# A change to a kernel

A Trainium2 kernel in Tile for eight cores. Each change is traced through the code before it is run; then its result is given, and at the end why.

## The inputs

From the reference program:

~~~python
D_MODEL = 1024
BATCH = 1
SEQ = 256
DEPTH = 1
MOBA_HEAD_DIM = 64
MOBA_HEADS = (D_MODEL // 2) // MOBA_HEAD_DIM
MOBA_WIDTH = MOBA_HEADS * MOBA_HEAD_DIM
MOBA_BLOCK = 256
MOBA_TOPK = 3
Q_BLOCK = 128
GLA_HEADS = 4
GLA_VAL_DIM = (D_MODEL // 2) // GLA_HEADS
GLA_KEY_DIM = GLA_VAL_DIM // 2
GLA_VWIDTH = GLA_HEADS * GLA_VAL_DIM
GLA_KWIDTH = GLA_HEADS * GLA_KEY_DIM
GLA_GATE_RANK = 16
GLA_GATE_TAU = 16.0
GLA_CHUNK = 64
MIX_WIDTH = MOBA_WIDTH + GLA_VWIDTH
IN_COLS = 3 * MOBA_WIDTH + 2 * GLA_KWIDTH + 2 * GLA_VWIDTH + GLA_GATE_RANK
D_FF = 256 * ((8 * D_MODEL // 3 + 255) // 256)
CONV_WIDTH = 3
ROPE_THETA = 10000.0
EPS = 1e-6
kernel_name = "hymba_moba_gla_convglu"
_drawn_inputs = setup_float32
def setup_float32(seed: int = 0) -> dict:
    key = jax.random.key(0)
    ks = jax.random.split(key, 16)
    f32 = jnp.float32
    D, L = D_MODEL, DEPTH
    nrm = lambda k, shape, fan: jax.random.normal(k, shape, f32) * (fan ** -0.5)
    return {
        "x": jax.random.normal(ks[0], (BATCH, SEQ, D), f32),
        "attn_norm_g": 1.0 + 0.02 * jax.random.normal(ks[1], (L, D), f32),
        "w_in": nrm(ks[2], (L, D, IN_COLS), D),
        "w_gate_up": nrm(ks[3], (L, GLA_GATE_RANK, GLA_KWIDTH), GLA_GATE_RANK),
        "b_gate": 0.1 * jax.random.normal(ks[4], (L, GLA_KWIDTH), f32),
        "gla_norm_g": 1.0 + 0.02 * jax.random.normal(ks[5], (L, GLA_HEADS, GLA_VAL_DIM), f32),
        "w_out": nrm(ks[6], (L, MIX_WIDTH, D), MIX_WIDTH),
        "ffn_norm_g": 1.0 + 0.02 * jax.random.normal(ks[7], (L, D), f32),
        "w_ffn_up": nrm(ks[8], (L, D, 2 * D_FF), D),
        "conv_w": nrm(ks[9], (L, CONV_WIDTH, 2 * D_FF), CONV_WIDTH),
        "conv_b": 0.02 * jax.random.normal(ks[10], (L, 2 * D_FF), f32),
        "w_ffn_down": nrm(ks[11], (L, D_FF, D), D_FF),
        "final_norm_g": 1.0 + 0.02 * jax.random.normal(ks[12], (D,), f32),
    }
def setup_float32(seed=0):
    import zlib
    import numpy as np
    out = dict(_drawn_inputs(seed))
    spreads = {}
    factors = {'attn_norm_g': 2.83,
     'b_gate': 3.184,
     'gla_norm_g': 6.462,
     'ffn_norm_g': 4.105,
     'conv_b': 4.192,
     'final_norm_g': 2.892}
    for name, (base, spread) in spreads.items():
        noise = np.random.default_rng([zlib.crc32(name.encode()), seed]).standard_normal(out[name].shape)
        drawn = base * np.exp(spread * noise) if base else spread * noise
        out[name] = __import__('jax').numpy.asarray(drawn.astype(out[name].dtype))
    for name, factor in factors.items():
        out[name] = (out[name] * factor).astype(out[name].dtype)
    return out
def setup_inputs():
    return {k: jnp.asarray(v).astype(jnp.bfloat16) for k, v in setup_float32(0).items()}
~~~

## The kernel

This version passes the check below.

~~~python
import contextlib
import numpy as np
import ml_dtypes
import concourse.bass as bass
from concourse import mybir
BF = mybir.dt.bfloat16
F32 = mybir.dt.float32
AF = mybir.ActivationFunctionType
OP = mybir.AluOpType
AX = mybir.AxisListType
RG = [list(range(8))]
S = 256
EPS = 1e-6
FT = [(0, 128), (128, 128), (256, 96)]
def input_shard_spec():
    ax = ("core_a", "core_b", "hbm")
    return {"w_out": (None, None, ax), "w_ffn_down": (None, ax, None)}
def _consts():
    bf = ml_dtypes.bfloat16
    p = np.arange(128)[:, None]
    n = np.arange(128)[None, :]
    dup = (p % 64 == n % 64).astype(np.float32)
    pos = np.arange(S, dtype=np.float64)[None, :]
    d = np.arange(128)[:, None] % 64
    inv = 1.0 / (10000.0 ** ((d % 32) / 32.0))
    ang = pos * inv
    cs = np.where(p < 64, np.cos(ang), np.where(d < 32, -np.sin(ang), np.sin(ang)))
    sel = [(4 * (p % 16) + q == np.arange(64)[None, :]).astype(np.float32) for q in range(4)]
    k = np.arange(64)
    blk = np.where(k[:, None] // 4 == k[None, :] // 4, 1.0 / 1024, 0.0).astype(np.float32)
    return (np.concatenate([dup, cs], 1).astype(bf),
            np.concatenate(sel, 1).astype(bf), blk)
def kernel(tc, ins, outs):
    nc = tc.nc
    dcs_np, sel_np, blk_np = _consts()
    dcs_d = nc.inline_tensor(dcs_np, name="c_dcs")
    sel_d = nc.inline_tensor(sel_np, name="c_sel")
    blk_d = nc.inline_tensor(blk_np, name="c_blk")
    pe, ve, ac, gp, sy = nc.tensor, nc.vector, nc.scalar, nc.gpsimd, nc.sync
    w_in = ins["w_in"][0].rearrange("(k p) c -> p k c", p=128)
    x_d = ins["x"][0]
    ET = mybir.EngineType
    with tc.sbuf_pool(name="sb", bufs=1) as P, tc.psum_pool(name="ps", bufs=1) as Q, \
            tc.manual_schedule(engines={ET.PE, ET.Activation, ET.DVE, ET.SP}), contextlib.ExitStack() as stack:
        def sb(shape, dt, name):
            return P.tile(shape, dt, name=name)
        def ps(shape, dt, name, bank):
            return Q.tile(shape, dt, name=name, tag=f"b{bank}")
        xin = [sb([128, 1024], BF, f"x{i}") for i in range(2)]
        prm = sb([8, 128], BF, "prm")
        dcs = sb([128, 384], BF, "dcs")
        wA = sb([128, 8, 16], BF, "wA")
        wB = sb([128, 8, 2, 64], BF, "wB")
        wD = sb([128, 8, 2, 128], BF, "wD")
        wC = sb([128, 8, 4, 64], BF, "wC")
        gup = sb([17, 64], BF, "gup")
        gB = sb([128, 64], BF, "gB")
        sy.dma_start(out=xin[0][:], in_=x_d[0:128, :])
        pid = sy.partition_id()
        o64 = pid * 64
        hh = pid // 2
        oth = (hh * 4 + 1 - pid) * 64
        ac.dma_start(out=prm[:], in_=ins["attn_norm_g"][0].rearrange("(k p) -> k p", p=128))
        ac.dma_start(out=xin[1][:], in_=x_d[128:256, :])
        ac.preload_act_table_set("natural_log_exp_and_others")
        sy.dma_start(out=wA[:], in_=w_in[:, :, 3072:3088])
        sy.dma_start(out=wB[:, :, 0, :], in_=w_in[:, :, bass.ds(hh * 64 + 1536, 64)])
        sy.dma_start(out=wB[:, :, 1, :], in_=w_in[:, :, bass.ds(hh * 64 + 1792, 64)])
        sy.dma_start(out=gup[0:16, :], in_=ins["w_gate_up"][0][:, bass.ds(hh * 64, 64)])
        sy.dma_start(out=gup[16:17, :], in_=ins["b_gate"][:, bass.ds(hh * 64, 64)])
        sy.dma_start(out=wD[:, :, 1, 0:64], in_=w_in[:, :, bass.ds(o64 + 512, 64)])
        sy.dma_start(out=dcs[:], in_=dcs_d[:])
        sy.dma_start(out=wD[:, :, 0, 0:64], in_=w_in[:, :, bass.ds(o64, 64)])
        sy.dma_start(out=wC[:, :, 0, :], in_=w_in[:, :, bass.ds(o64 + 2560, 64)])
        sy.dma_start(out=wC[:, :, 1, :], in_=w_in[:, :, bass.ds(o64 + 2048, 64)])
        sy.dma_start(out=wC[:, :, 2, :], in_=w_in[:, :, bass.ds(oth + 2048, 64)])
        sy.dma_start(out=wC[:, :, 3, :], in_=w_in[:, :, bass.ds(o64 + 1024, 64)])
        gcol = sb([128, 1], BF, "gcol")
        sy.dma_start(out=gB[:], in_=ins["gla_norm_g"].rearrange("o h d -> o (h d)")[0, bass.ds(o64, 64)].partition_broadcast(128))
        wO = sb([128, 8, 128], BF, "wO")
        wo_d = ins["w_out"][0].rearrange("(s r q) d -> s q r d", s=2, q=64)
        for s in range(2):
            sy.dma_start(out=wO[s * 64:(s + 1) * 64], in_=wo_d[s])
        sy.dma_start(out=gcol[:], in_=ins["ffn_norm_g"].rearrange("o d -> d o")[bass.ds(pid * 128, 128), :])
        cvr = sb([8, 352], BF, "cvr")
        sy.dma_start(out=cvr[0:6, :], in_=ins["conv_w"][0].rearrange("j (h c) -> (j h) c", h=2)[:, bass.ds(pid * 352, 352)])
        sy.dma_start(out=cvr[6:8, :], in_=ins["conv_b"].rearrange("o (h c) -> (o h) c", h=2)[:, bass.ds(pid * 352, 352)])
        wU = [sb([128, 4, 2, 352], BF, f"wU{k}") for k in range(2)]
        wu_d = ins["w_ffn_up"][0].rearrange("(k p) (h c) -> p k h c", p=128, h=2)
        def load_up(k, h):
            sy.dma_start(out=wU[k][:, :, h, :], in_=wu_d[:, k * 4:k * 4 + 4, h, bass.ds(pid * 352, 352)])
        load_up(0, 0)
        load_up(0, 1)
        load_up(1, 0)
        load_up(1, 1)
        wF = sb([128, 3, 1024], BF, "wF")
        wf_d = ins["w_ffn_down"][0]
        sel = sb([128, 256], BF, "sel")
        blk = sb([64, 64], F32, "blk")
        fg = sb([64, 256], BF, "fg")
        dup, cs = dcs[:, 0:128], dcs[:, 128:384]
        one = sb([128, 128], BF, "one")
        ve.memset(one[:], 1.0)
        wrm = sb([128, 512], BF, "wrm")
        ve.memset(wrm[:], 0.0)
        eps = sb([128, 1], F32, "eps")
        ve.memset(eps[:], EPS)
        inv1k = sb([128, 1], BF, "inv1k")
        ve.memset(inv1k[:], 1.0 / 1024)
        lr = sb([17, 256], BF, "lr")
        ve.memset(lr[:], 1.0)
        c18 = sb([128, 192], BF, "c18")
        ve.memset(c18[:], 0.125)
        ident = sb([128, 128], BF, "ident")
        U = sb([128, 128], BF, "U")
        Bm = sb([128, 128], BF, "Bm")
        Dm = sb([128, 128], BF, "Dm")
        mneg = sb([128, 128], BF, "mneg")
        kh = sb([128, 4, 256], BF, "kh")
        msk = sb([128, 2, 192], BF, "msk")
        hs = [sb([128, 2, 258], BF, f"hs{t}") for t in range(3)]
        xz = [sb([128, 8, 16, 4], BF, f"xz{a}") for a in range(2)]
        xsl = sb([128, 2, 128], BF, "xsl")
        cR = sb([128, 256], F32, "cR")
        R = sb([128, 256], F32, "R")
        gp.affine_select(ident[:], one[:], [[1, 128]], OP.is_equal, 0.0, base=0, channel_multiplier=-1)
        gp.affine_select(U[:], one[:], [[1, 128]], OP.is_ge, 0.0, base=0, channel_multiplier=-1)
        gp.affine_select(Bm[:], one[:], [[32, 4], [0, 32]], OP.is_ge, 0.0, base=15, channel_multiplier=-1)
        gp.tensor_tensor(Dm[:], U[:], Bm[:], OP.subtract)
        gp.affine_select(mneg[:], wrm[:, 0:128], [[-1, 128]], OP.is_ge, -1e30, base=0, channel_multiplier=1)
        for h in range(4):
            ve.memset(kh[:, h], 0.0)
        gp.tensor_copy(wD[:, :, 1, 64:96], wD[:, :, 1, 32:64])
        gp.tensor_copy(wD[:, :, 1, 96:128], wD[:, :, 1, 0:32])
        gp.tensor_copy(wD[:, :, 0, 64:96], wD[:, :, 0, 32:64])
        gp.tensor_copy(wD[:, :, 0, 96:128], wD[:, :, 0, 0:32])
        for r in range(2):
            gp.affine_select(msk[:, r, 0:128], c18[:, 0:128], [[64, 4], [1, 32]], OP.is_ge, 0.0, base=32 * r,
                             channel_multiplier=-1)
            gp.affine_select(msk[:, r, 128:192], c18[:, 0:64], [[64, 2], [1, 32]], OP.is_ge, 0.0, base=32 * r,
                             channel_multiplier=-1)
        def warm(n, bank):
            w = ps([128, 512], F32, f"wm{nc.next_id()}", bank)
            for _ in range(n):
                pe.matmul(w[:], lhsT=wrm[:, 0:128], rhs=wrm[:], start=True, stop=True)
        warm(5, 5)
        ss = sb([128, 2], F32, "ss")
        rs = sb([128, 2], F32, "rs")
        junk = sb([128, 1024], BF, "junk")
        xT = sb([128, 8, 256], BF, "xT")
        gat = sb([128, 8], F32, "gat")
        pg = ps([128, 8], BF, "pg", 7)
        pxT = [[ps([128, 4, 128], BF, f"pxT{i}{b}", ((0, 1), (3, 4))[i][b]) for b in range(2)] for i in range(2)]
        def tr(i, k):
            pe.transpose(pxT[i][k // 4][:, k % 4, :], xin[i][:, k * 128:(k + 1) * 128], ident[:])
        def ev(i, b):
            ve.tensor_tensor(xT[:, 4 * b:4 * b + 4, i * 128:(i + 1) * 128], pxT[i][b][:],
                             gat[:, 4 * b:4 * b + 4].unsqueeze(2).to_broadcast([128, 4, 128]), OP.mult)
        pe.transpose(pg[:], prm[0:8, :], ident[0:8, 0:8])
        ve.tensor_copy(gat[:], pg[:])
        for i in range(2):
            for k in range(8):
                tr(i, k)
            ac.activation(junk[:], xin[i][:], AF.Square, accum_out=ss[:, i:i + 1])
        ev(0, 0)
        ev(0, 1)
        ev(1, 0)
        ev(1, 1)
        lms = sb([128, 2], F32, "lms")
        nrs = sb([128, 2], F32, "nrs")
        ac.activation(lms[:], ss[:], AF.Ln, bias=eps[:], scale=1.0 / 1024)
        ac.activation(rs[:], lms[:], AF.Exp, scale=-0.5)
        rdg = sb([128, 2, 128], BF, "rdg")
        R_p = ps([128, 256], F32, "R_p", 7)
        for i in range(2):
            ac.activation(rdg[:, i, :], ident[:], AF.Copy, scale=rs[:, i:i + 1])
        lz = ps([16, 256], F32, "lz", 2)
        def lzm(i, ks):
            for k in ks:
                pe.matmul(lz[:, i * 128:(i + 1) * 128], lhsT=wA[:, k, :], rhs=xT[:, k, i * 128:(i + 1) * 128],
                          start=(k == 0), stop=(k == 7))
        lzm(0, range(8))
        lzm(1, range(4))
        for i in range(2):
            pe.matmul(R_p[:, i * 128:(i + 1) * 128], lhsT=one[:], rhs=rdg[:, i, :], start=True, stop=True)
        lzm(1, range(4, 8))
        ac.copy(R[:], R_p[:])
        ve.tensor_tensor(lr[0:16, :], lz[:], R[0:16, :], OP.mult)
        qk = [ps([128, 256], F32, f"qk{s}", (2, 4)[s]) for s in range(2)]
        def proj(s, ks):
            for k in ks:
                pe.matmul(qk[s][:], lhsT=wD[:, k, s, :], rhs=xT[:, k, :], start=(k == 0), stop=(k == 7))
        gqk = ps([128, 256], F32, "gqk", 3)
        def gproj(ks):
            for k in ks:
                pe.matmul(gqk[:], lhsT=wB[:, k].rearrange("p s c -> p (s c)"), rhs=xT[:, k, :], start=(k == 0), stop=(k == 7))
        za = sb([128, 2, 64], F32, "za")
        q2 = sb([128, 256], BF, "q2")
        k2 = sb([128, 256], BF, "k2")
        kr = sb([128, 256], BF, "kr")
        ls = sb([128, 2, 2, 64], BF, "ls")
        gqs = sb([128, 256], BF, "gqs")
        rf = sb([128, 4], F32, "rf")
        qx = sb([128, 256], BF, "qx")
        kx = sb([128, 4, 256], BF, "kx")
        qh = sb([128, 256], BF, "qh")
        mx = sb([128, 2], F32, "mx")
        sm = sb([128, 2], F32, "sm")
        pr = sb([128, 384], BF, "pr")
        vn = sb([128, 2, 192], BF, "vn")
        ex = sb([128, 2, 64], F32, "ex")
        gs = sb([128, 2, 64], F32, "gs")
        AT = sb([128, 6, 2, 32], BF, "AT")
        ATf = AT[:].rearrange("p j r t -> p (j r t)")
        osq = sb([128, 2, 128], BF, "osq")
        ors = sb([128, 2], F32, "ors")
        yn = sb([128, 2, 128], BF, "yn")
        yT = sb([128, 256], BF, "yT")
        pt = sb([128, 384], BF, "pt")
        hv = [slice(i * 128, (i + 1) * 128) for i in range(2)]
        gproj(range(5))
        zn = ps([128, 2, 64], F32, "zn", 7)
        for i in range(2):
            pe.matmul(zn[:, i, :], lhsT=lr[:, i * 128:(i + 1) * 128], rhs=gup[:], start=True, stop=True)
        gproj(range(5, 8))
        ve.tensor_tensor(cR[:], cs, R[:], OP.mult)
        ac.activation(za[:], zn[:], AF.Abs)
        ac.activation(za[:], za[:], AF.Exp, scale=-1.0)
        ac.activation(za[:], za[:], AF.Ln, bias=1.0)
        ve.tensor_tensor(gqs[:], gqk[:], R[:], OP.mult)
        ve.tensor_scalar(nrs[:], rs[:], -1.0, None, OP.mult)
        ve.tensor_scalar(lms[:], lms[:], -0.5, None, OP.mult)
        proj(1, range(5))
        gd = [ps([128, 256], F32, f"gd{s}", (0, 6)[s]) for s in range(2)]
        for s in (0, 1):
            hs_ = slice(64 * s, 64 * s + 64)
            pe.matmul(gd[s][:], lhsT=dup[hs_, :], rhs=gqs[hs_, :], start=True, stop=True)
        proj(1, range(5, 8))
        for i in range(2):
            ve.scalar_tensor_tensor(ls[:, i], zn[:, i].unsqueeze(1).to_broadcast([128, 2, 64]), 0.0,
                                    za[:, i].unsqueeze(1).to_broadcast([128, 2, 64]), OP.min, OP.subtract)
        ve.tensor_tensor(k2[:], qk[1][:], cR[:], OP.mult)
        proj(0, range(3))
        G = ps([128, 2, 256], F32, "G", 1)
        l0, l1 = [ls[:, i].rearrange("p c d -> p (c d)") for i in range(2)]
        pe.matmul(G[:, 0, 0:128], lhsT=l0, rhs=U[:], start=True, stop=True)
        pe.matmul(G[:, 0, 128:256], lhsT=l0, rhs=one[:], start=True, stop=False)
        pe.matmul(G[:, 0, 128:256], lhsT=l1, rhs=U[:], start=False, stop=True)
        pe.matmul(G[:, 1, 0:128], lhsT=l0, rhs=Dm[:], start=True, stop=True)
        pe.matmul(G[:, 1, 128:256], lhsT=l1, rhs=Dm[:], start=True, stop=True)
        proj(0, range(3, 6))
        kd = ps([128, 256], F32, "kd", 5)
        pe.matmul(kd[:], lhsT=dup, rhs=k2[:], start=True, stop=True)
        proj(0, range(6, 8))
        G4 = G[:, 0].rearrange("p (j r t) -> p j r t", j=4, r=2)
        for r in range(2):
            lo = slice(64 * r, 64 * r + 64)
            ac.activation(rf[lo, :], G4[lo, :, r, 15], AF.Copy, scale=1.0 / 16)
        ac.activation(qx[:], G[:, 1], AF.Exp, scale=1.0 / 16)
        def kexp(j):
            n = 64 * (j + 1)
            ac.activation(kx[:, j, 0:n], G[:, 0, 0:n], AF.Exp, bias=rf[:, j:j + 1], scale=-1.0 / 16)
        def khat(j):
            n = 64 * (j + 1)
            ve.tensor_tensor(kh[:, j, 0:n], gd[1][:, 0:n], kx[:, j, 0:n], OP.mult)
        sc = [ps([128, 128 * (i + 1)], F32, f"sc{i}", (4, 2)[i]) for i in range(2)]
        def smax(i):
            ve.tensor_reduce(mx[:, i:i + 1], sc[i][:], AX.X, OP.max)
            ve.tensor_scalar(mx[:, i:i + 1], mx[:, i:i + 1], -0.125, None, OP.mult)
        def sexp(i):
            ac.activation(pr[:, 128 * i:128 * (2 * i + 1)], sc[i][:], AF.Exp, bias=mx[:, i:i + 1], scale=0.125,
                          accum_out=sm[:, i:i + 1])
        vr_p = [ps([128, 256], F32, f"vr_p{i}", (7, 0)[i]) for i in range(2)]
        def vproj(i, ks=range(8)):
            for k in ks:
                pe.matmul(vr_p[i][:], lhsT=xT[:, k, i * 128:(i + 1) * 128],
                          rhs=wC[:, k].rearrange("p s c -> p (s c)"), start=(k == 0), stop=(k == 7))
        pA = [ps([128, 192], F32, f"pA{r}", (3, 5)[r]) for r in range(2)]
        def gscore(jc):
            for j, c in jc:
                for r in range(2):
                    lo = slice(64 * r, 64 * r + 64)
                    b = 2 * j + r
                    pe.matmul(pA[r][:, c * 32:(c + 1) * 32], lhsT=kh[lo, j, 128 * (c // 4):128 * (c // 4) + 128],
                              rhs=qh[lo, b * 32:(b + 1) * 32], start=True, stop=True)
        def amask(c0, c1):
            for r in range(2):
                ve.tensor_tensor(AT[:, c0:c1, r, :], pA[r][:, c0 * 32:c1 * 32].rearrange("p (j t) -> p j t", t=32),
                                 msk[:, r, c0 * 32:c1 * 32].rearrange("p (j t) -> p j t", t=32), OP.mult)
        def gateexp(i):
            ac.activation(ex[:, i], vr_p[i][:, 0:64], AF.Exp, scale=nrs[:, i:i + 1])
        def gates(i):
            ve.tensor_tensor(gs[:, i], vr_p[i][:, 0:64], gB[:], OP.mult)
        def vals(i):
            ac.activation(vn[:, i], vr_p[i][:, 64:256], AF.Copy, scale=rs[:, i:i + 1])
        def sig(i):
            ac.activation(ex[:, i], ex[:, i], AF.Ln, bias=1.0)
            ac.activation(ex[:, i], ex[:, i], AF.Exp, scale=-1.0)
            gp.tensor_tensor(gs[:, i], gs[:, i], ex[:, i], OP.mult)
        oy = [ps([128, 192], F32, f"oy{i}", (1, 2)[i]) for i in range(2)]
        def onorm(i):
            ac.activation(osq[:, i], oy[i][:, 0:128], AF.Square, accum_out=ors[:, i:i + 1])
            ac.activation(ors[:, i:i + 1], ors[:, i:i + 1], AF.Ln, bias=eps[:], scale=1.0 / 128)
            ac.activation(ors[:, i:i + 1], ors[:, i:i + 1], AF.Exp, bias=lms[:, i:i + 1], scale=-0.5)
        def ynat(i):
            ve.scalar_tensor_tensor(yn[:, i, 64:128], oy[i][:, 0:64], ors[:, i:i + 1], gs[:, i], OP.mult, OP.mult)
        def ymoba(i):
            ve.tensor_scalar(yn[:, i, 0:64], oy[i][:, 128:192], sm[:, i:i + 1], None, OP.mult)
        kexp(0)
        kexp(1)
        ac.copy(kr[:], kd[:])
        ve.tensor_tensor(qh[:], gd[0][:], qx[:], OP.mult)
        khat(0)
        khat(1)
        ve.tensor_tensor(q2[:], qk[0][:], cR[:], OP.mult)
        kexp(2)
        kexp(3)
        vproj(0)
        vals(0)
        gates(0)
        gscore(((0, 0), (1, 1)))
        pe.matmul(sc[0][:], lhsT=ident[:], rhs=mneg[:], start=True, stop=False)
        pe.matmul(sc[0][:], lhsT=q2[:, 0:128], rhs=kr[:, 0:128], start=False, stop=True)
        pe.matmul(sc[1][:, 128:256], lhsT=ident[:], rhs=mneg[:], start=True, stop=False)
        pe.matmul(sc[1][:, 128:256], lhsT=q2[:, 128:256], rhs=kr[:, 128:256], start=False, stop=True)
        pe.matmul(sc[1][:, 0:128], lhsT=q2[:, 128:256], rhs=kr[:, 0:128], start=True, stop=True)
        amask(0, 2)
        khat(2)
        smax(0)
        gateexp(0)
        vproj(1, range(4))
        sexp(0)
        pe.matmul(oy[0][:, 0:128], lhsT=ATf[:, 0:128], rhs=vn[:, 0, 0:128], start=True, stop=True)
        vproj(1, range(4, 8))
        khat(3)
        vals(1)
        gates(1)
        smax(1)
        sig(0)
        gscore(((2, 2), (2, 4), (3, 3), (3, 5)))
        pt_p = ps([128, 384], BF, "pt_p", 4)
        pe.transpose(pt_p[:, 0:128], pr[:, 0:128], ident[:])
        onorm(0)
        ve.tensor_copy(pt[:, 0:128], pt_p[:, 0:128])
        sexp(1)
        amask(2, 6)
        pe.matmul(oy[0][:, 128:192], lhsT=pt[:, 0:128], rhs=vn[:, 0, 128:192], start=True, stop=True)
        gateexp(1)
        ve.reciprocal(sm[:], sm[:])
        ymoba(0)
        ynat(0)
        yTp = ps([128, 256], BF, "yTp", 6)
        pe.transpose(yTp[:, hv[0]], yn[:, 0], ident[:])
        for b in (1, 2):
            pe.transpose(pt_p[:, b * 128:(b + 1) * 128], pr[:, b * 128:(b + 1) * 128], ident[:])
        pe.matmul(oy[1][:, 0:128], lhsT=ATf[:, 128:256], rhs=vn[:, 0, 0:128], start=True, stop=False)
        pe.matmul(oy[1][:, 0:128], lhsT=ATf[:, 256:384], rhs=vn[:, 1, 0:128], start=False, stop=True)
        ve.tensor_copy(yT[:, hv[0]], yTp[:, hv[0]])
        ve.tensor_copy(pt[:, 128:384], pt_p[:, 128:384])
        onorm(1)
        sig(1)
        warm(2, 7)
        pe.matmul(oy[1][:, 128:192], lhsT=pt[:, 128:256], rhs=vn[:, 0, 128:192], start=True, stop=False)
        pe.matmul(oy[1][:, 128:192], lhsT=pt[:, 256:384], rhs=vn[:, 1, 128:192], start=False, stop=True)
        ymoba(1)
        ynat(1)
        pe.transpose(yTp[:, hv[1]], yn[:, 1], ident[:])
        ve.tensor_copy(yT[:, hv[1]], yTp[:, hv[1]])
        gpid = gp.partition_id()
        for i in range(2):
            gp.tensor_copy(xsl[:, i, :], xin[i][:, bass.ds(gpid * 128, 128)])
        for t in range(3):
            gp.memset(hs[t][:, :, 0:2], 0.0)
        for a in range(2):
            gp.memset(xz[a][:], 0.0)
        gcf = sb([128, 1], F32, "gcf")
        Y = sb([128, 8, 256], BF, "Y")
        X1 = sb([128, 8, 256], BF, "X1")
        SS = sb([128, 8, 2], F32, "SS")
        xr = sb([128, 8, 32], BF, "xr")
        drs = [sb([128, 1024], BF, f"drecv{a}") for a in range(2)]
        FGs = [sb([64, 8, 256], BF, f"FG{a}") for a in range(2)]
        cc = stack.enter_context(tc.collective(
            replica_groups=RG, shared_outs=[t[:] for t in (Y, X1, SS, xr, *drs, *FGs)], sems=10))
        def send(i, out, in_, **kw):
            n = cc.remote_dma_broadcast_einops(out, in_, remote_sem=cc.sems[i], **kw)
            cc.wait_inc(cc.sems[i], n, acquire=[out])
        for i in range(2):
            send((0, 9)[i], Y[:, :, hv[i]], yT[:, hv[i]], repeat="R p f -> S p R f")
        ve.tensor_copy(gcf[:], gcol[:])
        cvT = sb([128, 3, 8], F32, "cvT")
        cvp = ps([128, 3, 8], BF, "cvp", 7)
        for t, (c0, cn) in enumerate(FT):
            pe.transpose(cvp[0:cn, t, :], cvr[:, c0:c0 + cn], ident[0:8, 0:8])
        ve.tensor_copy(cvT[:, 0:2, :], cvp[:, 0:2, :])
        ve.tensor_copy(cvT[0:96, 2, :], cvp[0:96, 2, :])
        def cv(t, j, h):
            cn = FT[t][1]
            return cvT[0:cn, t, j * 2 + h:j * 2 + h + 1]
        dg = [None] + [sb([FT[t][1], 2, 3, FT[t][1]], BF, f"dg{t}") for t in (1, 2)]
        for h in range(2):
            for j in range(3):
                ve.tensor_scalar(dg[1][:, h, j, :], ident[:], cv(1, j, h), None, OP.mult)
                ac.activation(dg[2][:, h, j, :], ident[0:96, 0:96], AF.Copy, scale=cv(2, j, h))
        x1p = [ps([128, 128], F32, f"x1p{i}", (5, 3)[i]) for i in range(2)]
        x1g = sb([128, 256], BF, "x1g")
        sqs = sb([128, 256], BF, "sqs")
        x1o = sb([128, 256], BF, "x1o")
        ssp = ps([128, 2], F32, "ssp", 4)
        sso = sb([128, 2], F32, "sso")
        for i in range(2):
            pe.matmul(x1p[i][:], lhsT=xsl[:, i, :], rhs=ident[:], start=True, stop=False)
        warm(2, 0)
        for i in range(2):
            for r in range(8):
                pe.matmul(x1p[i][:], lhsT=wO[:, r, :], rhs=Y[:, r, hv[i]], start=False, stop=(r == 7))
            if i == 0:
                warm(2, 0)
        for i in range(2):
            ve.tensor_scalar(x1g[:, hv[i]], x1p[i][:], gcf[:], None, OP.mult)
            ac.activation(sqs[:, hv[i]], x1p[i][:], AF.Square)
        for i in range(2):
            ac.copy(x1o[:, hv[i]], x1p[i][:])
        for i in range(2):
            pe.matmul(ssp[:, i:i + 1], lhsT=sqs[:, hv[i]], rhs=inv1k[:], start=True, stop=True)
        warm(3, 0)
        ve.tensor_copy(sso[:], ssp[:])
        for i in range(2):
            send(1 + i, X1[:, :, hv[i]], x1g[:, hv[i]], repeat="R p f -> S p R f")
        send(3, SS[:], sso[:], repeat="R p f -> S p R f")
        send(4, xr[:], x1o[:], rearrange="R d (S t) -> S d R t", sizes=dict(t=32))
        tot = sb([128, 2], F32, "tot")
        ve.memset(wF[0:1, :, 0:1], 0.0)
        for t, (c0, cn) in enumerate(FT):
            sy.dma_start(out=wF[0:cn, t, :], in_=wf_d[c0:c0 + cn, :])
        sy.dma_start(out=sel[:], in_=sel_d[:])
        sy.dma_start(out=blk[:], in_=blk_d[:])
        sy.dma_start(out=fg[:], in_=ins["final_norm_g"].rearrange("(q j) -> q j", q=4).partition_broadcast(16))
        hT = [sb([128, 256], BF, f"hT{t}") for t in range(3)]
        hps = [ps([128, 2, 256], F32, f"hp{t}", t) for t in range(3)]
        def up(t, lo, n, hs_=(0, 1), ks=range(8)):
            c0, cn = FT[t]
            for h in hs_:
                for k in ks:
                    pe.matmul(hps[t][0:cn, h, lo:lo + n], lhsT=wU[k // 4][:, k % 4, h, c0:c0 + cn], rhs=X1[:, k, lo:lo + n],
                              start=(k == 0), stop=(k == 7))
        up(0, 0, 128)
        up(1, 0, 128)
        up(0, 128, 128)
        ve.tensor_reduce(tot[:], SS[:].rearrange("p r i -> p i r"), AX.X, OP.add)
        ac.activation(tot[:], tot[:], AF.Ln, bias=eps[:])
        ac.activation(tot[:], tot[:], AF.Exp, scale=-0.5)
        rd2 = sb([128, 2, 128], BF, "rd2")
        rbp = ps([128, 256], F32, "rbp", 7)
        for i in range(2):
            ve.tensor_scalar(rd2[:, i, :], ident[:], tot[:, i:i + 1], None, OP.mult)
            pe.matmul(rbp[:, i * 128:(i + 1) * 128], lhsT=one[:], rhs=rd2[:, i, :], start=True, stop=True)
        ac.preload_act_table_set("silu_and_others")
        rb = sb([128, 256], F32, "rb")
        ve.tensor_copy(rb[:], rbp[:])
        up(1, 128, 128)
        up(2, 0, 256)
        def scale(t):
            cn = FT[t][1]
            ve.tensor_tensor(hs[t][0:cn, :, 2:258], hps[t][0:cn], rb[0:cn].unsqueeze(1).to_broadcast([cn, 2, 256]), OP.mult)
        gts = [sb([128, 256], BF, f"gt{t}") for t in range(3)]
        def silu(t, g, vbias):
            cn = FT[t][1]
            ac.activation(gts[t][0:cn, :], g, AF.Silu, bias=cv(t, 3, 0) if vbias else 0.0)
        def gate(t, v, vbias):
            cn = FT[t][1]
            v4, g4 = [y.rearrange("p (s a t) -> p s a t", a=2, t=16) for y in (v, gts[t][0:cn, :])]
            for a in range(2):
                o = hT[t][0:cn, a * 128:(a + 1) * 128].rearrange("p (s t) -> p s t", t=16)
                if vbias:
                    ve.scalar_tensor_tensor(o, v4[:, :, a, :], cv(t, 3, 1), g4[:, :, a, :], OP.add, OP.mult)
                else:
                    ve.tensor_tensor(o, v4[:, :, a, :], g4[:, :, a, :], OP.mult)
        cvb = [sb([128, 2, 256], BF, "cv0")]
        def tap2(t, h):
            cn = FT[t][1]
            ac.activation(cvb[t][0:cn, h, :], hs[t][0:cn, h, 2:258], AF.Identity, bias=cv(t, 3, h), scale=cv(t, 2, h))
        def taps(t, h, js=(1, 0)):
            cn = FT[t][1]
            c = cvb[t][0:cn, h, :]
            for j in js:
                ve.scalar_tensor_tensor(c, hs[t][0:cn, h, j:j + 256], cv(t, j, h), c, OP.mult, OP.add)
        scale(0)
        tap2(0, 0)
        tap2(0, 1)
        scale(1)
        taps(0, 0)
        silu(0, cvb[0][:, 0, :], False)
        taps(0, 1, (1,))
        scale(2)
        taps(0, 1, (0,))
        gate(0, cvb[0][:, 1, :], False)
        hc = [None] + [ps([128, 2, 256], F32, f"hc{t}", (7, 0)[t - 1]) for t in (1, 2)]
        def conv_pe(t):
            cn = FT[t][1]
            for h in range(2):
                for j in range(3):
                    pe.matmul(hc[t][0:cn, h, :], lhsT=dg[t][:, h, j, :], rhs=hs[t][0:cn, h, j:j + 256], start=(j == 0), stop=(j == 2))
        dps = [[ps([128, 512], F32, f"dp{a}{h}", ((3, 4), (5, 6))[a][h]) for h in range(2)] for a in range(2)]
        def down(t, a):
            cn = FT[t][1]
            for h in range(2):
                pe.matmul(dps[a][h][:], lhsT=hT[t][0:cn, a * 128:(a + 1) * 128], rhs=wF[0:cn, t, h * 512:(h + 1) * 512],
                          start=(t == 0), stop=(t == 2))
        conv_pe(1)
        silu(1, hc[1][:, 0, :], True)
        gate(1, hc[1][:, 1, :], True)
        conv_pe(2)
        silu(2, hc[2][0:96, 0, :], True)
        ac.preload_act_table_set("natural_log_exp_and_others")
        gate(2, hc[2][0:96, 1, :], True)
        for t in range(3):
            for a in range(2):
                down(t, a)
        fin = [ps([64, 256], F32, f"fin{a}", 1 + a) for a in range(2)]
        for a in range(2):
            for q in range(4):
                gp.tensor_copy(xz[a][:, 2 * q:2 * q + 2, :, q], xr[:, 2 * q:2 * q + 2, 16 * a:16 * a + 16])
            for r in range(8):
                pe.matmul(fin[a][:, (r % 2) * 128:(r % 2) * 128 + 128], lhsT=xz[a][:, r].rearrange("p t q -> p (t q)"),
                          rhs=ident[:], start=(r == 0), stop=False)
        od = outs[0][0].rearrange("(s a t) (q j) -> a (t q) s j", s=8, a=2, q=4)
        for a in range(2):
            ds_ = sb([128, 1024], BF, f"dsend{a}")
            ve.tensor_copy(ds_[:, 0:512], dps[a][0][:])
            ac.copy(ds_[:, 512:1024], dps[a][1][:])
            send(5 + a, drs[a][:], ds_[:], rearrange="R (S t) d -> S (R t) d", sizes=dict(t=16))
        fs = [sb([64, 1], F32, f"fs{a}") for a in range(2)]
        fr = [sb([64, 1], F32, f"fr{a}") for a in range(2)]
        ft = [ps([64, 1], F32, f"ft{a}", (7, 0)[a]) for a in range(2)]
        for a in range(2):
            for q in range(4):
                pe.matmul(fin[a][:], lhsT=sel[:, q * 64:(q + 1) * 64], rhs=drs[a][:, q * 256:(q + 1) * 256], start=False, stop=(q == 3))
            if a == 1:
                pe.matmul(ft[0][:], lhsT=blk[:], rhs=fs[0][:], start=True, stop=True)
                ac.activation(fr[0][:], ft[0][:], AF.Ln, bias=eps[0:64])
                ac.activation(fr[0][:], fr[0][:], AF.Exp, scale=-0.5)
            fj = sb([64, 256], BF, f"fj{a}")
            ac.activation(fj[:], fin[a][:], AF.Square, accum_out=fs[a][:])
        for a in range(2):
            if a == 1:
                pe.matmul(ft[a][:], lhsT=blk[:], rhs=fs[a][:], start=True, stop=True)
                ac.activation(fr[a][:], ft[a][:], AF.Ln, bias=eps[0:64])
                ac.activation(fr[a][:], fr[a][:], AF.Exp, scale=-0.5)
            fo = sb([64, 256], BF, f"fo{a}")
            ve.scalar_tensor_tensor(fo[:], fin[a][:], fr[a][:], fg[:], OP.mult, OP.mult)
            send(7 + a, FGs[a][:], fo[:], repeat="R p f -> S p R f")
            sy.dma_start(out=od[a], in_=FGs[a][:])
~~~

## The check

Each version is built for the chip and then run in the instruction-level simulator with its race detector on. The run must end, and the outputs must be finite and agree with the reference within bounds. A version can fail by a data race, a semaphore race, a deadlock, NaN or inf, wrong values, a read of memory that it has not written, or a refusal by the build. The simulator fills memory that was never written with NaN and refuses most reads of bytes that still belong to an earlier tile. Tile gives a tile its slot at its first write; tiles of one tag take their slots in the order in which the code first writes them, while other ready work may be reordered; a deadlock over slots is found when the kernel is built.

## Change 1, to the kernel above

~~~diff
--- before.py
+++ after.py
@@ -127,7 +127,7 @@
         gp.affine_select(U[:], one[:], [[1, 128]], OP.is_ge, 0.0, base=0, channel_multiplier=-1)
         gp.affine_select(Bm[:], one[:], [[32, 4], [0, 32]], OP.is_ge, 0.0, base=15, channel_multiplier=-1)
         gp.tensor_tensor(Dm[:], U[:], Bm[:], OP.subtract)
-        gp.affine_select(mneg[:], wrm[:, 0:128], [[-1, 128]], OP.is_ge, -1e30, base=0, channel_multiplier=1)
+        gp.affine_select(mneg[:], wrm[:, 0:128], [[-1, 128]], OP.is_ge, 1e30, base=0, channel_multiplier=1)
         for h in range(4):
             ve.memset(kh[:, h], 0.0)
         gp.tensor_copy(wD[:, :, 1, 64:96], wD[:, :, 1, 32:64])
@@ -170,10 +170,9 @@
         nrs = sb([128, 2], F32, "nrs")
         ac.activation(lms[:], ss[:], AF.Ln, bias=eps[:], scale=1.0 / 1024)
         ac.activation(rs[:], lms[:], AF.Exp, scale=-0.5)
-        rdg = sb([128, 2, 128], BF, "rdg")
+        rs16 = sb([128, 2], BF, "rs16")
+        ac.activation(rs16[:], lms[:], AF.Exp, scale=-0.5)
         R_p = ps([128, 256], F32, "R_p", 7)
-        for i in range(2):
-            ac.activation(rdg[:, i, :], ident[:], AF.Copy, scale=rs[:, i:i + 1])
         lz = ps([16, 256], F32, "lz", 2)
         def lzm(i, ks):
             for k in ks:
@@ -182,7 +181,7 @@
         lzm(0, range(8))
         lzm(1, range(4))
         for i in range(2):
-            pe.matmul(R_p[:, i * 128:(i + 1) * 128], lhsT=one[:], rhs=rdg[:, i, :], start=True, stop=True)
+            pe.matmul(R_p[:, i * 128:(i + 1) * 128], lhsT=rs16[:, i:i + 1].to_broadcast([128, 128]), rhs=ident[:], start=True, stop=True)
         lzm(1, range(4, 8))
         ac.copy(R[:], R_p[:])
         ve.tensor_tensor(lr[0:16, :], lz[:], R[0:16, :], OP.mult)
@@ -240,7 +239,6 @@
             ve.scalar_tensor_tensor(ls[:, i], zn[:, i].unsqueeze(1).to_broadcast([128, 2, 64]), 0.0,
                                     za[:, i].unsqueeze(1).to_broadcast([128, 2, 64]), OP.min, OP.subtract)
         ve.tensor_tensor(k2[:], qk[1][:], cR[:], OP.mult)
-        proj(0, range(3))
         G = ps([128, 2, 256], F32, "G", 1)
         l0, l1 = [ls[:, i].rearrange("p c d -> p (c d)") for i in range(2)]
         pe.matmul(G[:, 0, 0:128], lhsT=l0, rhs=U[:], start=True, stop=True)
@@ -248,10 +246,10 @@
         pe.matmul(G[:, 0, 128:256], lhsT=l1, rhs=U[:], start=False, stop=True)
         pe.matmul(G[:, 1, 0:128], lhsT=l0, rhs=Dm[:], start=True, stop=True)
         pe.matmul(G[:, 1, 128:256], lhsT=l1, rhs=Dm[:], start=True, stop=True)
-        proj(0, range(3, 6))
+        proj(0, range(4))
         kd = ps([128, 256], F32, "kd", 5)
         pe.matmul(kd[:], lhsT=dup, rhs=k2[:], start=True, stop=True)
-        proj(0, range(6, 8))
+        proj(0, range(4, 8))
         G4 = G[:, 0].rearrange("p (j r t) -> p j r t", j=4, r=2)
         for r in range(2):
             lo = slice(64 * r, 64 * r + 64)
@@ -265,10 +263,9 @@
             ve.tensor_tensor(kh[:, j, 0:n], gd[1][:, 0:n], kx[:, j, 0:n], OP.mult)
         sc = [ps([128, 128 * (i + 1)], F32, f"sc{i}", (4, 2)[i]) for i in range(2)]
         def smax(i):
-            ve.tensor_reduce(mx[:, i:i + 1], sc[i][:], AX.X, OP.max)
-            ve.tensor_scalar(mx[:, i:i + 1], mx[:, i:i + 1], -0.125, None, OP.mult)
+            ve.tensor_reduce(mx[:, i:i + 1], sc[i][:], AX.X, OP.min)
         def sexp(i):
-            ac.activation(pr[:, 128 * i:128 * (2 * i + 1)], sc[i][:], AF.Exp, bias=mx[:, i:i + 1], scale=0.125,
+            ac.activation(pr[:, 128 * i:128 * (2 * i + 1)], sc[i][:], AF.Exp, bias=mx[:, i:i + 1], scale=-1.0,
                           accum_out=sm[:, i:i + 1])
         vr_p = [ps([128, 256], F32, f"vr_p{i}", (7, 0)[i]) for i in range(2)]
         def vproj(i, ks=range(8)):
@@ -293,9 +290,7 @@
             ve.tensor_tensor(gs[:, i], vr_p[i][:, 0:64], gB[:], OP.mult)
         def vals(i):
             ac.activation(vn[:, i], vr_p[i][:, 64:256], AF.Copy, scale=rs[:, i:i + 1])
-        def sig(i):
-            ac.activation(ex[:, i], ex[:, i], AF.Ln, bias=1.0)
-            ac.activation(ex[:, i], ex[:, i], AF.Exp, scale=-1.0)
+        def gmul(i):
             gp.tensor_tensor(gs[:, i], gs[:, i], ex[:, i], OP.mult)
         oy = [ps([128, 192], F32, f"oy{i}", (1, 2)[i]) for i in range(2)]
         def onorm(i):
@@ -312,58 +307,61 @@
         ve.tensor_tensor(qh[:], gd[0][:], qx[:], OP.mult)
         khat(0)
         khat(1)
-        ve.tensor_tensor(q2[:], qk[0][:], cR[:], OP.mult)
+        ve.scalar_tensor_tensor(q2[:], qk[0][:], -0.125, cR[:], OP.mult, OP.mult)
         kexp(2)
         kexp(3)
         vproj(0)
-        vals(0)
-        gates(0)
         gscore(((0, 0), (1, 1)))
         pe.matmul(sc[0][:], lhsT=ident[:], rhs=mneg[:], start=True, stop=False)
         pe.matmul(sc[0][:], lhsT=q2[:, 0:128], rhs=kr[:, 0:128], start=False, stop=True)
         pe.matmul(sc[1][:, 128:256], lhsT=ident[:], rhs=mneg[:], start=True, stop=False)
         pe.matmul(sc[1][:, 128:256], lhsT=q2[:, 128:256], rhs=kr[:, 128:256], start=False, stop=True)
         pe.matmul(sc[1][:, 0:128], lhsT=q2[:, 128:256], rhs=kr[:, 0:128], start=True, stop=True)
+        vals(0)
+        gateexp(0)
+        khat(2)
         amask(0, 2)
-        khat(2)
         smax(0)
-        gateexp(0)
-        vproj(1, range(4))
+        khat(3)
+        smax(1)
+        vproj(1, range(2))
+        pe.matmul(oy[0][:, 0:128], lhsT=ATf[:, 0:128], rhs=vn[:, 0, 0:128], start=True, stop=True)
+        vproj(1, range(2, 8))
+        gscore(((2, 2), (2, 4), (3, 3), (3, 5)))
+        pt_p = ps([128, 128], BF, "pt_p", 6)
+        pt_q = ps([128, 256], BF, "pt_q", 4)
         sexp(0)
-        pe.matmul(oy[0][:, 0:128], lhsT=ATf[:, 0:128], rhs=vn[:, 0, 0:128], start=True, stop=True)
-        vproj(1, range(4, 8))
-        khat(3)
+        sexp(1)
+        pe.transpose(pt_p[:], pr[:, 0:128], ident[:])
+        gates(0)
+        ve.tensor_copy(pt[:, 0:128], pt_p[:])
+        amask(2, 6)
         vals(1)
+        gateexp(1)
+        onorm(0)
+        pe.matmul(oy[0][:, 128:192], lhsT=pt[:, 0:128], rhs=vn[:, 0, 128:192], start=True, stop=True)
+        for b in (1, 2):
+            pe.transpose(pt_q[:, (b - 1) * 128:b * 128], pr[:, b * 128:(b + 1) * 128], ident[:])
+        pe.matmul(oy[1][:, 0:128], lhsT=ATf[:, 128:256], rhs=vn[:, 0, 0:128], start=True, stop=False)
+        pe.matmul(oy[1][:, 0:128], lhsT=ATf[:, 256:384], rhs=vn[:, 1, 0:128], start=False, stop=True)
+        ve.reciprocal(sm[:], sm[:])
         gates(1)
-        smax(1)
-        sig(0)
-        gscore(((2, 2), (2, 4), (3, 3), (3, 5)))
-        pt_p = ps([128, 384], BF, "pt_p", 4)
-        pe.transpose(pt_p[:, 0:128], pr[:, 0:128], ident[:])
-        onorm(0)
-        ve.tensor_copy(pt[:, 0:128], pt_p[:, 0:128])
-        sexp(1)
-        amask(2, 6)
-        pe.matmul(oy[0][:, 128:192], lhsT=pt[:, 0:128], rhs=vn[:, 0, 128:192], start=True, stop=True)
-        gateexp(1)
-        ve.reciprocal(sm[:], sm[:])
+        ac.activation(ex[:], ex[:], AF.Ln, bias=1.0)
+        ac.activation(ex[:], ex[:], AF.Exp, scale=-1.0)
+        gmul(0)
+        gmul(1)
         ymoba(0)
+        ve.tensor_copy(pt[:, 128:384], pt_q[:])
         ynat(0)
+        pe.matmul(oy[1][:, 128:192], lhsT=pt[:, 128:256], rhs=vn[:, 0, 128:192], start=True, stop=False)
+        pe.matmul(oy[1][:, 128:192], lhsT=pt[:, 256:384], rhs=vn[:, 1, 128:192], start=False, stop=True)
+        onorm(1)
         yTp = ps([128, 256], BF, "yTp", 6)
         pe.transpose(yTp[:, hv[0]], yn[:, 0], ident[:])
-        for b in (1, 2):
-            pe.transpose(pt_p[:, b * 128:(b + 1) * 128], pr[:, b * 128:(b + 1) * 128], ident[:])
-        pe.matmul(oy[1][:, 0:128], lhsT=ATf[:, 128:256], rhs=vn[:, 0, 0:128], start=True, stop=False)
-        pe.matmul(oy[1][:, 0:128], lhsT=ATf[:, 256:384], rhs=vn[:, 1, 0:128], start=False, stop=True)
         ve.tensor_copy(yT[:, hv[0]], yTp[:, hv[0]])
-        ve.tensor_copy(pt[:, 128:384], pt_p[:, 128:384])
-        onorm(1)
-        sig(1)
-        warm(2, 7)
-        pe.matmul(oy[1][:, 128:192], lhsT=pt[:, 128:256], rhs=vn[:, 0, 128:192], start=True, stop=False)
-        pe.matmul(oy[1][:, 128:192], lhsT=pt[:, 256:384], rhs=vn[:, 1, 128:192], start=False, stop=True)
         ymoba(1)
         ynat(1)
+        warm(2, 7)
         pe.transpose(yTp[:, hv[1]], yn[:, 1], ident[:])
         ve.tensor_copy(yT[:, hv[1]], yTp[:, hv[1]])
         gpid = gp.partition_id()
@@ -449,12 +447,11 @@
         up(0, 128, 128)
         ve.tensor_reduce(tot[:], SS[:].rearrange("p r i -> p i r"), AX.X, OP.add)
         ac.activation(tot[:], tot[:], AF.Ln, bias=eps[:])
-        ac.activation(tot[:], tot[:], AF.Exp, scale=-0.5)
-        rd2 = sb([128, 2, 128], BF, "rd2")
+        tot16 = sb([128, 2], BF, "tot16")
+        ac.activation(tot16[:], tot[:], AF.Exp, scale=-0.5)
         rbp = ps([128, 256], F32, "rbp", 7)
         for i in range(2):
-            ve.tensor_scalar(rd2[:, i, :], ident[:], tot[:, i:i + 1], None, OP.mult)
-            pe.matmul(rbp[:, i * 128:(i + 1) * 128], lhsT=one[:], rhs=rd2[:, i, :], start=True, stop=True)
+            pe.matmul(rbp[:, i * 128:(i + 1) * 128], lhsT=tot16[:, i:i + 1].to_broadcast([128, 128]), rhs=ident[:], start=True, stop=True)
         ac.preload_act_table_set("silu_and_others")
         rb = sb([128, 256], F32, "rb")
         ve.tensor_copy(rb[:], rbp[:])
~~~

### Trace

1. Hunks in order.
- `mneg` fill goes from -1e30 to 1e30.
- `rdg` goes; `rs16` [128,2] bf16 is written by a second `Exp` of `lms`.
- The `R_p` matmuls (bank 7) take a broadcast of `rs16` as stationary operand and `ident` as moving operand.
- `proj(0)` (bank 2) is split 4+4, after `G`, instead of 3+3+2.
- `smax` becomes one min reduce; `sexp` takes scale -1.0.
- `sig` becomes `gmul`; Ln and Exp run over all of `ex`.
- `q2` gets a factor -0.125.
- The attention section is reordered. `pt_p` [128,128] moves to bank 6; `pt_q` [128,256] takes bank 4.
- `warm(2, 7)` and `onorm(1)` move.
- `rd2` goes; `tot16` and a broadcast matmul into `rbp` replace it.

2. Sign of the softmax: does every term flip together? Let s be the true scaled score. `q2 = qk0 * -0.125 * cR`, so an allowed position of `sc` holds -s. A masked one holds -s + 1e30, because `ident` times `mneg` adds the fill. `OP.min` then gives -max(s) over allowed positions. The diagonal is always allowed, so no row is all fill. `sexp` computes exp(-1.0*(-s) - max s) = exp(s - max s). A masked position gives exp(-1e30) = 0, finite in fp32. The factor -0.125 is a power of two, so the bf16 rounding of `q2` is unchanged. `sc[1][:, 0:128]` has no mask, as the second query half needs. The old `mx * -0.125` must vanish, and it does.

3. The identity trick: is `R_p[m,n]` still rs of token n? The Trainium skill's TensorE page gives lhsT.T @ rhs: the sum over k of rs16[k,i] * ident[k,n], which is rs16[n,i] for every m. Formerly it was the sum of one * rdg, with rdg the bf16 rounding of rs on the diagonal. The same rounding occurs here, once. `tot16` follows the same algebra, and `tot` still holds the Ln result when `tot16` reads it. A search for later users of `rd2`, `rdg` or the exponentiated `tot` finds none; `rs` itself is still written and feeds `vals`, `nrs`.

4. Legality of the broadcast stationary operand. It is bf16 in SBUF, 128 partitions in dim 0 and one free dim of step 0, count 128. `rs16[:, 1:2]` starts 2 bytes in, which is a multiple of the element size. The skill's TensorE page allows fast weight load for column steps from -1023 to 1024, and 0 lies inside. Both operands are bf16. The `Exp` into bf16 has no accumulator, so no low-precision accumulation is added. The new `scalar_tensor_tensor` has one PSUM input, `qk[0]`, and SBUF `cR`, so the one-PSUM-input limit holds.

5. `lms` is later overwritten by `ve.tensor_scalar(lms[:], lms[:], -0.5, ...)`. Could `rs16` read the new value? Its read is written earlier, and Tile tracks write-after-read, so the overwrite waits.

6. Banks, tag by tag.
- b2: `lz` → `qk0` → `sc1` → `oy1`. `lz` is read by the `lr` product before `zn` and thus before `proj(0)` in order. `q2` reads `qk0` before `sc1`. `smax(1)` and `sexp(1)` read `sc1` before the first `oy1` matmul.
- b4: `qk1` → `sc0` → `pt_q` → `ssp`. `sexp(0)` precedes the `pt_q` transposes; their reader is `ve.tensor_copy(pt[:, 128:384], pt_q[:])`.
- b6: `gd1` → `pt_p` → `yTp`. The last `gd1` reader is `khat(3)`, written before the `pt_p` transpose. `pt_p` is copied out long before `yTp`.
- b7: `zn` → `vr_p0` → warm → `cvp`. `vals(0)`, `gateexp(0)`, `gates(0)` all precede `warm(2, 7)`.
- b0: `gd0` → `vr_p1`; `qh` is the reader. b1: `G` → `oy0`; `kexp(3)` precedes it.
No tile is first written ahead of a remaining reader of its predecessor.

7. Is there a cycle among the in-order queues? PE: vproj(0), gscore, sc, vproj(1) 0-1, oy0 left, vproj(1) 2-7, gscore, pt_p, oy0 right, pt_q, oy1 left, oy1 right, yTp. ACT: kexp(3), vals(0), gateexp(0), sexp(0), sexp(1), vals(1), gateexp(1), onorm(0), Ln, Exp, onorm(1). DVE: q2, khat(2), amask(0,2), smax(0), khat(3), smax(1), gates(0), pt copy, amask(2,6), reciprocal, gates(1), ymoba(0), pt copy, ynat(0), yT copy, ymoba(1), ynat(1).
- First trip: oy0 left needs amask(0,2) and vals(0), which need only the first gscore and vproj(0).
- Middle: the second gscore needs khat(3), and DVE reaches that after smax(0), which needs `sc0`, earlier on PE. pt_p needs sexp(0). oy0 right needs the pt copy and, through the bank, onorm(0); onorm(0) needs vproj(1), already issued before.
- Last: oy1 right needs the pt_q copy, which follows ymoba(0), which needs oy0 right, earlier on PE. `yTp` needs ynat(0), which needs gmul(0); this needs gates(0) and the ACT pair, none of which waits for PE work later than vproj(1). ymoba(1) needs oy1 right.
Every edge points to earlier work; no cycle.

8. Accumulation bits. `vproj(1)` is interrupted by an `oy0` matmul, but banks 0 and 1 differ, so the open group keeps its bits. `proj(0)` is interrupted by `kd` in bank 5, and 0-3 plus 4-7 cover each k once with start at 0 and stop at 7. `oy1` right opens with start only after the left group has stopped; bits are cleared, not data.

9. Indices and first reads. `sexp(1)` writes `pr[:, 128:384]`; b = 1, 2 fill `pt_q` columns 0:128 and 128:256, copied to `pt[:, 128:384]`, as used. The Ln over `ex[:]` follows both `gateexp` calls. `gmul(i)` follows both `gates`. `reciprocal` covers both `sm` columns after both `sexp`. `onorm(1)` comes before `ynat(1)` and reads the finished left half.

10. Simultaneous readers of one bank: `gates(0)` on DVE against ACT reads of `vr_p0`, and `ymoba(0)` against `onorm(0)` in bank 1. Tile serializes same-bank pairs of two engines within a tensor. GpSimd `gmul` touches only SBUF.

11. Weighing: no fault was found. The riskiest new access is the step-0 `rs16[:, i:i+1].to_broadcast([128, 128])` as weights, closed by the alignment and column-step rules and by the `Exp` into `rs16` that writes both columns. A smaller risk is slot order in b6, closed by `khat(3)` preceding the `pt_p` transpose. The forecast is a pass.

Verdict before the run: it passes the check (chance of passing: 88 in 100).

### Result

The version passed the check.

## Why change 1 passed

A near version produced NaN or inf:

~~~text
concourse.bass_interp.WorkerFailure: Worker process crashed during simulation: 1 (exit code 1), 2 (exit code 1), 3 (exit code 1), 4 (exit code 1), 5 (exit code 1), 6 (exit code 1), 7 (exit code 1), 8 (exit code 1)
Worker 1 raised bass_rust.NonfiniteError: pt_p_400 has 16384 nan elements, 100%
(The other workers' errors are in this exception's `raised`, and on stderr.)
~~~

From that version to this one:

~~~diff
--- before.py
+++ after.py
@@ -331,7 +331,7 @@
         pt_p = ps([128, 128], BF, "pt_p", 6)
         pt_q = ps([128, 256], BF, "pt_q", 4)
-        pe.transpose(pt_p[:], pr[:, 0:128], ident[:])
         sexp(0)
         sexp(1)
+        pe.transpose(pt_p[:], pr[:, 0:128], ident[:])
         gates(0)
         ve.tensor_copy(pt[:, 0:128], pt_p[:])
~~~

The change rebuilds the order of the attention section, and one place where a reordering can break it is the first read of `pr`. That tile has two writers: `sexp(0)` fills `pr[:, 0:128]` and `sexp(1)` fills `pr[:, 128:384]`. In this version `sexp(0)` and `sexp(1)` stand before `pe.transpose(pt_p[:], pr[:, 0:128], ident[:])`, so Tile, which derives dependencies from the accesses already traced, makes the transpose wait for ScalarE.

The near version moves only that transpose, to just above `sexp(0)`. No earlier line writes `pr`, so the transpose has no producer to wait for; the later `sexp(0)` can only be ordered after it. The simulator fills unwritten memory with NaN, and the message reports `pt_p_400 has 16384 nan elements, 100%`: 128 × 128, the whole of `pt_p`. The rule comes from the check's description and from how Tile tracks accesses; the message confirms it.

The softmax's other pieces also agree. With -0.125 in `q2`, the 1e30 fill, `OP.min` and `scale=-1.0`, allowed entries become exp(s - max s) and masked ones zero.

The trace in hindsight. Step 7 carries the deciding order, "pt_p needs sexp(0)", and lists `sexp(0)` and `sexp(1)` on ACT; step 9, beside its checks of `ex`, `gs` and `sm`, follows of `pr` only columns 128:384 and leaves out columns 0:128, so the place where the near version broke is covered by one clause without a quoted line. Step 11 names the step-0 `rs16` weights as the riskiest access instead. The pass settles, for the check, the doubts over those weights, the slot order in bank 6 and the queue order of step 7; it settles nothing about the chip, where this is not run.

To carry over. When a reordering moves a transpose past the activations that fill its source, find the writer of exactly the columns read and confirm that it stands earlier in the code, because Tile orders a read only after writes already traced.
